# A change to a kernel

A Trainium2 kernel in raw Bass. Each change is traced through the code before it is run; then its result is given, and at the end why.

## The inputs

From the reference program:

~~~python
D_MODEL = 1024
BATCH = 1
SEQ = 256
DEPTH = 1
HEAD_DIM = 64
N_SWA_HEADS = 8
N_SWA_KV = 2
WINDOW = 128
BLOCK = 128
N_DSA_HEADS = 4
N_IDX_HEADS = 4
IDX_DIM = 64
TOPK_MAX = 256
N_MEM_HEADS = 4
MEM_LEN = 256
N_BRANCH = 3
D_FF = 4 * D_MODEL
ROPE_THETA = 10000.0
EPS = 1e-6
SWA_WIDTH = N_SWA_HEADS * HEAD_DIM
SWA_KV_WIDTH = N_SWA_KV * HEAD_DIM
DSA_WIDTH = N_DSA_HEADS * HEAD_DIM
MEM_WIDTH = N_MEM_HEADS * HEAD_DIM
IN_SPLITS = (SWA_WIDTH, SWA_KV_WIDTH, SWA_KV_WIDTH,
             DSA_WIDTH, HEAD_DIM, HEAD_DIM,
             N_IDX_HEADS * IDX_DIM, IDX_DIM, N_IDX_HEADS,
             MEM_WIDTH, N_BRANCH * D_MODEL)
D_IN = sum(IN_SPLITS)
DEPTH_2 = 2
N_A_LAYERS = DEPTH_2 // 2
N_B_LAYERS = DEPTH_2 - N_A_LAYERS
DN_ALPHA = (2.0 * DEPTH_2) ** 0.25
DN_BETA = (8.0 * DEPTH_2) ** -0.25
LN_EPS = 1e-5
FFN_DIM = int(math.ceil(8 * D_MODEL / 3 / 256)) * 256
SGU_HIDDEN = 4 * D_MODEL
SGU_HALF = SGU_HIDDEN // 2
SGU_GROUPS = 8
SGU_CHUNK = 128
N_HEADS = 16
def setup_inputs(seed=0):
    out = dict(first_inputs(seed))
    for name, value in second_inputs(seed + 1).items():
        if name != "x":
            out[name + "_2"] = value
    return out
def setup_inputs(seed=0):
    import zlib
    import numpy as np
    out = dict(_drawn_inputs(seed))
    spreads = {}
    factors = {'g_mix': 3.291,
     'b_gate': 8.0,
     'sinks': 23.624,
     'g_mem': 8.0,
     'g_mlp': 3.131,
     'g_final': 2.758,
     'rel_table_2': 4.062,
     'sgu_ln_g_2': 8.0,
     'sgu_ln_b_2': 51.02,
     'sgu_b_s_2': 4.737,
     'cmp_b1_2': 22.891}
    for name, (base, spread) in spreads.items():
        noise = np.random.default_rng([zlib.crc32(name.encode()), seed]).standard_normal(out[name].shape)
        drawn = base * np.exp(spread * noise) if base else spread * noise
        out[name] = jnp.asarray(drawn.astype(out[name].dtype))
    for name, factor in factors.items():
        out[name] = (out[name] * factor).astype(out[name].dtype)
    return out
~~~

## The kernel

This version passes the check below. Parts that the changes do not touch are left out, as marked.

~~~python
from contextlib import ExitStack
import numpy as np
import concourse.bass as bass
from concourse import mybir
F32 = mybir.dt.float32
I32 = mybir.dt.int32
BF16 = mybir.dt.bfloat16
F32R = mybir.dt.float32r
ACT = mybir.ActivationFunctionType
ALU = mybir.AluOpType
AX = mybir.AxisListType
P = 128
S = 256
NB = S // P
D = 1024
KT = D // P
# ... lines 17 to 29 left out
ALPHA = (2.0 * 2) ** 0.25
# ... lines 31 to 52 left out
V_GMIX, V_GMEM, V_GMLP, V_GFIN, V_LNG, V_LNB, V_BG, N_VEC = 0, 1, 2, 3, 4, 10, 16, 19
# ... lines 54 to 91 left out
def plan_tiles():
# ... lines 93 to 138 left out
    for seq, name in enumerate(names):
        if name[0] == "m":
            bank = name[1] % MLP_BODY
        elif name[0:2] == ("n", 2):
            bank = 2 + name[3]
        elif name[0] == "hm":
            bank = 3 - name[1]
        elif name[0] == "rel":
            bank = 3
        elif name[0] == "vec":
            bank = 5
        elif name == ("cr", 1):
            bank = 4
        elif name[0:2] == ("ch", 1):
            bank = 5 + name[2]
        elif name[0] == "ov" and name[1] < N_PAIR - 3:
# ... lines 155 to 166 left out
LAST = {("wout", 3), ("md", MLP_CHUNKS - 1), ("so", 7), ("wo", 3)} | {("w2", f, FFN_CHUNKS - 1) for f in range(N_FFN)}
# ... lines 168 to 183 left out
def by_token(name):
    if name[0] in ("w1", "w3"):
        return name[1] in TOK and name[2] == 0
    return name[0] in ("proj", "sv") or name in (("mu", 0), ("mu", 1), ("kv", KV_ORDER[0]), ("kv", KV_ORDER[1]))
def split_shift(q):
# ... lines 189 to 193 left out
    if name[0] in ("wout", "wo"):
# ... lines 195 to 206 left out
ACC_DONE = {2: ("wout", 3), 3: ("md", MLP_CHUNKS - 1), 4: ("w2", 0, FFN_CHUNKS - 1), 5: ("so", 7),
            6: ("w2", 1, FFN_CHUNKS - 1), 7: ("w2", 2, FFN_CHUNKS - 1), 8: ("wo", 3),
            9: ("w2", 3, FFN_CHUNKS - 1)}
ACC_NORM = {name: n for n, name in ACC_DONE.items()}
# ... lines 211 to 216 stand in the diff
    return (half, half + 2) if n < 2 else (2 * half, 2 * half + 1)
PAIRS = {}
for _s in MIX1:
    if _s[0] == "I":
        for _a in range(2):
            PAIRS[("I", 2 * _s[1] + _a)] = len(PAIRS)
    elif _s[0] == "S":
# ... lines 224 to 229 left out
def two_blocks(nc, t, out):
    ctx = ExitStack()
    with ctx:
        def sb(name, shape, dt=F32):
            return ctx.enter_context(nc.sbuf_tensor(name, shape, dt))
        def place(offset):
# ... lines 236 to 239 left out
        def sem(name):
            return ctx.enter_context(nc.semaphore(name))
        banks = [ctx.enter_context(nc.psum_tensor(f"bank{i}", [P, 512], F32)) for i in range(8)]
        acc = banks[4:8]
        score_banks = banks[4:7]
        o_bank = banks[7]
        place(128)
        ring = sb("ring", [P, SLOTS, UNIT])
        resid = sb("resid", [P, NB, D])
        xn = sb("xn", [P, NB, D])
        hT_hi = sb("hT_hi", [P, KT, S], F32R)
        hT_lo = sb("hT_lo", [P, KT, S], F32R)
        act_out = sb("act_out", [P, 4, 512])
        gain_rows = sb("gain_rows", [P, 2, D])
        gain_bc, bias_bc = gain_rows[:, 0, :], gain_rows[:, 1, :]
        place(128)
# ... lines 256 to 261 left out
        place(128)
# ... lines 263 to 266 left out
        place(192)
        split = sb("split", [P, SPLIT, 2, UNIT + SPARE], F32R)
        place(128)
# ... lines 270 to 274 left out
        eps = sb("eps", [P, 2])
        table = sb("table", [P, 1])
        stats = sb("stats", [P, NB, 4, 6])
        mv = sb("mv", [P, NB, 2])
        msq = sb("msq", [P, NB])
        sd = sb("sd", [P, NB])
# ... lines 281 to 288 left out
        best = sb("best", [P, 8])
        cmax = sb("cmax", [P, NH])
        csum = sb("csum", [P, NH])
        crcp = sb("crcp", [P, NH])
        pos_i = sb("pos_i", [P, NB], I32)
# ... lines 294 to 299 stand in the diff
            n = int(np.prod(shape))
            a = (arena if of is None else of)[:, at[0]:at[0] + n]
            at[0] += n
            if len(shape) == 1:
                return a
# ... lines 305 to 312 left out
        memt = take(at, NB, D, of=shared_rows)
        vec_rows = take(at, D, of=shared_rows)[0:N_VEC]
# ... lines 315 to 338 left out
        both_hT = (hT_hi, hT_lo)
# ... lines 340 to 374 left out
        unit_used = sem("unit_used")
        hi_ready = sem("hi_ready")
        split_ready = sem("split_ready")
        hT_rounded, hT_ready = sem("hT_rounded"), sem("hT_ready")
# ... lines 379 to 383 left out
        fills = sem("fills")
        gb_in = sem("gb_in")
        sgu_in = sem("sgu_in")
        cw2_in = sem("cw2_in")
        cmp_in, cmp_used = [sem(f"cmp_in{h}") for h in range(2)], sem("cmp_used")
# ... lines 389 to 394 stand in the diff
        roped_ready = sem("roped_ready")
        score_done = sem("score_done")
        score_read = [sem(f"score_read{i}") for i in range(3)]
        neg_ready, exp_ready, prob_ready = sem("neg_ready"), sem("exp_ready"), sem("prob_ready")
        pv_done, o_read = sem("pv_done"), sem("o_read")
# ... lines 400 to 413 left out
        dve_step, act_step, pool_step = sem("dve_step"), sem("act_step"), sem("pool_step")
        def bank_of(name):
            return banks[TILES[name][0]]
        def tile_ready(eng, name):
            eng.wait_ge(tile_done, TILES[name][2] + 1)
            return bank_of(name)
        def tile_copied(eng, name):
            eng.wait_ge(tile_read[TILES[name][0]], TILES[name][1] + 1)
        def frees(name):
            return tile_read[TILES[name][0]]
        def slot(name):
            return UNITS[name] % SLOTS
        def halves(q, n):
            place = split_slot(q)
            if place == EXTRA:
                return [r.rearrange("p k s -> p (k s)")[:, 0:n] for r in both_two]
            at = split_shift(q)
            return [split[:, place, part, at:at + n] for part in range(2)]
# ... lines 432 to 435 left out
            def link(ins):
                ins.then_inc(step, 1)
                count[0] += 1
                eng.wait_ge(step, count[0])
# ... lines 440 to 442 left out
        def attention(n):
            tiles = []
            if n < 2:
                for h in range(8):
                    kv, j = h // 4, h % 4
                    part = slice(64 * kv, 64 * kv + 64)
# ... lines 449 to 453 left out
            else:
                for b in range(NB):
                    for h in (0, 2, 1, 3):
                        part = slice(64 * (h % 2), 64 * (h % 2) + 64)
                        qs = slice(b * P, (b + 1) * P)
# ... lines 459 to 487 left out
        def _(sp):
            for b in range(NB):
                sp.dma_start(resid[:, b, :], t["x"][0, b * P:(b + 1) * P, :]).then_inc(x_in[b], 16)
# ... lines 491 to 498 left out
            mu = t["w_mlp_in"][0].rearrange("(k p) c -> p k c", p=P)
# ... lines 500 to 600 left out
            sp.wait_ge(unit_used, UNITS[("w2", 1, FFN_CHUNKS - 1)] + 1)
# ... lines 602 to 610 left out
            for b in range(NB):
                for h in range(2):
                    sp.wait_ge(xn_ready, 4 * 9 + 2 * b + h + 1)
                    sp.dma_start(out[0, b * P:(b + 1) * P, h * 512:(h + 1) * 512],
                                 resid[:, b, h * 512:(h + 1) * 512]).then_inc(stored, 16)
            sp.wait_ge(stored, 16 * 4)
        @block.tensor
        def _(pe):
# ... lines 619 to 622 left out
            def settle(ins):
                if owed[0]:
                    ins.then_inc(unit_used, owed[0])
# ... lines 626 to 663 left out
            def branch(o, unit, k0, ks, cols, at):
                for k in range(ks):
                    for w, a, start, stop in passes(k, ks - 1):
# ... lines 667 to 669 left out
            def down_half(unit, act, b):
                for k in range(2):
                    for w, a, _, _ in passes(k, 1):
                        for h in range(2):
                            ins = mm(acc[b * 2 + h][:, :], act(a, k)[:, b * P:(b + 1) * P],
                                     unit[w][:, k, h * 512:(h + 1) * 512], False, False)
                            settle(ins)
                return ins
            def down_split(unit, act):
                for b in range(NB):
                    ins = down_half(unit, act, b)
# ... lines 681 to 689 stand in the diff
                            settle(ins)
                    return ins
                add(0, 0, 0)
                add(0, 0, 1)
                units.append(last())
                add(1, 0, 0).then_inc(half_done, 1)
                add(1, 0, 1).then_inc(half_done, 1)
# ... lines 697 to 706 stand in the diff
                o = open_tile(("n", n, b, h))
                for k in range(4):
                    ins = turn(o[:, k * P:(k + 1) * P], rows[:, b, (h * 4 + k) * P:(h * 4 + k + 1) * P])
                    if k == 0:
# ... lines 711 to 716 left out
            def down_all(kind, n):
                def unit(i):
                    have((kind, i))
                    if kind == "wout":
# ... lines 721 to 725 left out
            def clear_acc():
                nil = zeros[:, :].bitcast(BF16)
                for a in acc:
                    settle(mm(a[:, :], nil[:, 0:P], nil[:, 0:512], True, False))
            def keep_warm(n):
                nil = zeros[:, :].bitcast(BF16)
                for _ in range(n):
                    settle(mm(acc[0][:, :], nil[:, 0:P], nil[:, 0:512], True, True))
# ... lines 734 to 775 left out
            for b in range(NB):
                o = open_tile(("mv", b))
# ... lines 778 to 799 left out
            tile_copied(pe, ("mv", 1))
# ... lines 801 to 806 left out
                tiles = [open_pair(("I", 2 * half + a)) for a in range(2)]
# ... lines 808 to 1302 left out
            down_half(unit, rows, 1).then_inc(unit_used, 1)
# ... lines 1304 to 1307 left out
        def _(act):
            link = chained(act, act_step)
            act.dma_start(const[:, 0:P], t["consts"][:, 0:P]).then_inc(ident_in, 16)
            for row, n, src in ((V_GMIX, 1, t["g_mix"]), (V_GMEM, 1, t["g_mem"]), (V_GMLP, 1, t["g_mlp"]),
# ... lines 1312 to 1314 left out
                                (V_BG, 3, t["b_gate"].rearrange("a (r d) -> (a r) d", d=D))):
# ... lines 1316 to 1318 left out
            def round_unit(name, i=None, offset=0):
                u, q = UNITS[name] + offset, SPLITS[name] + offset
                n = width(name)
                free = split_free(name) if i is None else i * BODY + (u - SPLIT + 1)
                act.wait_ge(arrived[u % SLOTS], (0 if i is None else i * (16 * BODY // SLOTS)) + arrival(u))
                if i is not None or free:
                    act.wait_ge(unit_used, free)
                if name == ("wout", 3):
                    act.wait_ge(unit_used, UNITS[("pdm", 1)] + 1)
                elif name == ("so", 7):
                    act.wait_ge(hid_ready, MLP_CHUNKS + FFN_CHUNKS + 8)
                act.activation(halves(q if i is None else q + BODY, n)[0], ring[:, u % SLOTS, 0:n],
# ... lines 1331 to 1338 stand in the diff
            def gain(n, b, h):
                if n == 1 and b == 0:
                    act.wait_ge(hT_ready, 4)
                name = ("n", n, b, h)
                o = tile_ready(act, name)
                for k in range(4):
                    kt = 4 * h + k
                    g = colv[:, kt * N_VEC + n:kt * N_VEC + n + 1]
                    bias = colv[:, kt * N_VEC + V_LNB + n - 4:kt * N_VEC + V_LNB + n - 3] if n >= 4 else zeros[:, 0:1]
                    ins = act.activation(hT_tmp[:, kt, b * P:(b + 1) * P], o[:, k * P:(k + 1) * P], ACT.Identity,
                                         bias=bias, scale=g)
                ins.then_inc(frees(name), 1)
            def round_half(n, b, h):
                hi = both_two[0] if n == 1 else hT_hi
                tile_copied(act, ("n", n, b, h))
                act.activation(hi[:, 4 * h:4 * h + 4, b * P:(b + 1) * P], hT_tmp[:, 4 * h:4 * h + 4, b * P:(b + 1) * P],
                               ACT.Copy).then_inc(hT_rounded, 1)
# ... lines 1356 to 1366 left out
            def load_table(func):
                act.activation(table[:], eps[:, 0:1], func)
            def round_turned(n, b):
                for h in range(2):
                    o = tile_ready(act, ("n", n, b, h))
                    act.activation(hT_hi[:, 4 * h:4 * h + 4, b * P:(b + 1) * P],
                                   o[:, :].rearrange("p (k s) -> p k s", k=4), ACT.Copy).then_inc(hT_rounded, 1)
            def norm(n, between, after=None):
                load_table(ACT.Sqrt)
# ... lines 1376 to 1383 left out
            def copy_tile(name, dst, cols=S, scale=None):
                o = tile_ready(act, name)
                if scale is None:
                    ins = act.activation(dst, o[:, 0:cols], ACT.Copy)
                else:
                    ins = act.activation(dst, o[:, 0:cols], ACT.Copy, scale=scale)
                ins.then_inc(frees(name), 1)
            act.wait_ge(fills, 1)
            load_table(ACT.Sqrt)
# ... lines 1393 to 1415 left out
            for b in range(NB):
                copy_tile(("mv", b), vm[:, b, :])
            round_unit(("gate", 2))
            def gate(i, f):
                f += 2 * i
                o = tile_ready(act, ("g", f))
                row = (f % 8) * N_VEC + V_BG + f // 8
                act.activation(gate_tile(f), o[:, 0:S], ACT.Tanh, scale=0.5,
                               bias=colv[:, row:row + 1]).then_inc(frees(("g", f)), 1)
# ... lines 1425 to 1430 left out
            def exps(n):
# ... lines 1432 to 1435 left out
                for k, tile in enumerate(attention(n)):
                    s = probs_of(n)[:, k, 0:tile[2]]
                    ins = act.activation(s, s, ACT.Exp, bias=neg_max[:, m, k:k + 1], accum_out=row_sum[:, m, k:k + 1])
                ins.then_inc(exp_ready, 1)
            def copy_probs(n):
                tiles = attention(n)
                for p in range(4):
                    o = tile_ready(act, ("T", n, p))
# ... lines 1444 to 1448 left out
                    act.activation(dst, src, ACT.Copy).then_inc(frees(("T", n, p)), 1)
# ... lines 1450 to 1454 left out
            for s in ACT1:
                if s[0] == "G":
                    gate(*s[1:])
                elif s[0] == "R":
                    round_unit(s[1:])
                elif s[0] == "E":
                    exps(s[1])
                elif s[0] == "T":
# ... lines 1463 to 1465 left out
            round_unit(("pdm", 1))
            round_unit(("wout", 0))
            for ft in range(KT):
                act.wait_ge(merged_raw, ft + 1)
# ... lines 1470 to 1477 stand in the diff
            def mlp():
                first = ("mu", 1)
                seq = TILES[("m", 2)][2] + 1 - 2
                turns = (MLP_CHUNKS - 1) // MLP_BODY
# ... lines 1482 to 1484 left out
                def round_hidden(c):
                    o = tile_ready(act, ("hm", c))
# ... lines 1487 to 1509 left out
            def ffn(f, following, between=None):
# ... lines 1511 to 1520 left out
                if f in TOK:
# ... lines 1522 to 1525 left out
                    o = tile_ready(act, ("ht", f))
# ... lines 1527 to 1565 left out
            def gelu_v(i, b):
                o = tile_ready(act, ("sv", i, b))
                act.activation(vtok[:, b, i * UC:(i + 1) * UC], o[:, 0:S], ACT.Gelu).then_inc(frees(("sv", i, b)), 1)
# ... lines 1569 to 1578 left out
            for i in range(8):
                for f in range(2):
                    o = tile_ready(act, ("su", 2 * i + f))
                    act.activation(uT[:, 2 * i + f, :], o[:, 0:S], ACT.Gelu).then_inc(frees(("su", 2 * i + f)), 1)
                round_unit(mixer[i + 11])
                if i == 1:
                    for b in range(NB):
                        act.wait_ge(sgu_var, b + 1)
                        act.activation(sd[:, b:b + 1], mv[:, b, 1:2], ACT.Sqrt, bias=eps[:, 1:2]).then_inc(sgu_sd, 1)
# ... lines 1588 to 1594 left out
            def copy_values(s, b):
                o = tile_ready(act, ("kv", s, b))
                act.activation(vv[:, (s - 3) // 2 * NB + b, :, 0:HD], o[:, 0:S].rearrange("p (g d) -> p g d", g=NG),
                               ACT.Copy).then_inc(frees(("kv", s, b)), 1)
# ... lines 1599 to 1617 left out
            def compressed(s):
                for m in range(2):
                    o = tile_ready(act, ("ch", s, m))
                    act.activation(hidc[:, s, m, :, 0:N_CMP], o[:, 0:HD].rearrange("p (g i) -> p g i", g=NG)[:, :, 0:N_CMP],
                                   ACT.Gelu, bias=colv[:, V_B1 + 2 * s + m:V_B1 + 2 * s + m + 1]).then_inc(
                                       frees(("ch", s, m)), 1)
            def copy_raw(s):
                o = tile_ready(act, ("cr", s))
                act.activation(hid_tok[:, s, :], o[:, 0:S], ACT.Copy).then_inc(frees(("cr", s)), 1)
# ... lines 1627 to 1634 left out
            def copy_compressed():
# ... lines 1636 to 1640 left out
                ins.then_inc(frees(("ck",)), 1)
# ... lines 1642 to 1647 left out
            ins.then_inc(frees(("cv",)), 1)
            o = tile_ready(act, ("qg",))
            act.activation(nsa_gT, o[0:3 * NH, 0:S], ACT.Tanh, scale=0.5).then_inc(frees(("qg",)), 1)
            def queries(i):
                copy_tile(("q", i), qT[:, i, :], scale=HD ** -0.5)
            def pair_exps(i, pairs=range(4)):
                m = i % PROBS
                for p in pairs:
                    act.wait_ge(score_taken, 4 * i + p + 1)
                    for k in (2 * p, 2 * p + 1):
                        s = prob[pair_place(i)][:, k, 0:P * (p // 2 + 1)]
                        ins = act.activation(s, s, ACT.Exp, bias=neg_max[:, m, k:k + 1], scale=-1.0,
                                             accum_out=row_sum[:, m, k:k + 1])
                if p == 3:
                    ins.then_inc(exps_ready, 1)
            def pair_probs(i):
                for p in range(4):
                    o = tile_ready(act, ("pt", i, p))
                    w = P * (p // 2 + 1)
                    act.activation(probT[:, p].rearrange("p a k q -> p a (k q)")[:, :, 0:w],
                                   o[:, :].rearrange("p (a s) -> p a s", a=2)[:, :, 0:w],
                                   ACT.Copy).then_inc(frees(("pt", i, p)), 1)
# ... lines 1670 to 1673 left out
            def compressed_probs(c):
                o = tile_ready(act, ("ct", c))
                act.activation(pcT[:, 2 * c:2 * c + 2, :].rearrange("p g q -> p (g q)"), o[:, :],
                               ACT.Copy).then_inc(frees(("ct", c)), 1)
            def round_attended(i):
                if i == 0:
                    act.wait_ge(unit_used, UNITS[("q", 3)] + 1)
                o = tile_ready(act, ("ov", i))
                act.activation(hT_hi[:, i, :], o[:, 0:S], ACT.Copy).then_inc(attended_rounded, 1)
# ... lines 1683 to 1725 left out
        def _(dve):
            link = chained(dve, dve_step)
            dve.sem_inc(split_ready, AHEAD)
            def angles():
# ... lines 1730 to 1732 left out
                for b in range(NB):
                    ins = dve.tensor_scalar(ang[:, 0, b, :], freq, pos_f[:, b:b + 1], None, ALU.mult)
                link(ins)
                magic = 1.5 * 2.0 ** 23
                link(dve.tensor_scalar(ang[:, 1], ang[:, 0], 1.0 / (2 * np.pi), magic, ALU.mult, ALU.add))
                link(dve.tensor_scalar(ang[:, 1], ang[:, 1], magic, None, ALU.subtract))
                rest = 2 * np.pi
                for k in range(4):
                    part = float(np.round(rest * 2.0 ** (5 + 8 * k)) / 2.0 ** (5 + 8 * k)) if k < 3 else float(np.float32(rest))
                    rest -= part
                    link(dve.scalar_tensor_tensor(out=ang[:, 0], in0=ang[:, 1], scalar=-part, in1=ang[:, 0],
                                                  op0=ALU.mult, op1=ALU.add))
                pi = float(np.nextafter(np.float32(np.pi), np.float32(0)))
                link(dve.tensor_scalar(ang[:, 2], ang[:, 0], pi, -pi, ALU.min, ALU.max))
                link(dve.scalar_tensor_tensor(out=ang[:, 1], in0=ang[:, 2], scalar=-1.0, in1=ang[:, 2],
                                              op0=ALU.mult, op1=ALU.max))
                dve.tensor_scalar(ang[:, 3], ang[:, 1], -1.0, float(np.pi / 2), ALU.mult, ALU.add).then_inc(angle_ready, 1)
            def low_unit(name, i=None, offset=0):
                u, q = UNITS[name] + offset, SPLITS[name] + offset
                dve.wait_ge(hi_ready, (0 if i is None else i * BODY) + (q + 1))
                if i is None and ORDER[u - 1] in BY_POOL:
                    dve.wait_ge(split_ready, AHEAD + q)
                n = width(name)
                hi, lo = halves(q if i is None else q + BODY, n)
                dve.tensor_tensor(lo, ring[:, u % SLOTS, 0:n], hi.bitcast(F32), ALU.subtract).then_inc(split_ready, 1)
            def low_next(name, k):
                low_unit(ORDER[UNITS[name] + k])
            def norm_rows(n):
                src = memt if n == 1 else resid
                if n == 1:
                    dve.wait_ge(mem_in, 16)
                for b in range(NB):
                    if n == 0:
                        dve.wait_ge(x_in[b], 16)
                    for h in range(2):
                        ins = dve.bn_stats(stats[:, b, h, :], src[:, b, h * 512:(h + 1) * 512])
                    link(ins)
                    link(dve.bn_aggr(mv[:, b, :], stats[:, b, 0:2, :]))
                    dve.scalar_tensor_tensor(out=msq[:, b:b + 1], in0=mv[:, b, 0:1], scalar=mv[:, b, 0:1],
                                             in1=mv[:, b, 1:2], op0=ALU.mult, op1=ALU.add).then_inc(var_ready, 1)
                    dve.wait_ge(sd_ready, NB * n + b + 1)
                    link(dve.reciprocal(rstd[:, b:b + 1], sd[:, b:b + 1]))
# ... lines 1775 to 1778 left out
                    dve.tensor_scalar(xn[:, b, :], src[:, b, :], rstd[:, b:b + 1], None, ALU.mult).then_inc(xn_ready, 2)
            def norm_turned(n):
                hi, lo = both_two if n == 1 else both_hT
                def gain(h):
                    name = ("n", n, 1, h)
                    o = tile_ready(dve, name)
                    for k in range(4):
                        kt = 4 * h + k
                        g = colv[:, kt * N_VEC + n:kt * N_VEC + n + 1]
                        ins = dve.tensor_scalar(hT_tmp[:, kt, P:S], o[:, k * P:(k + 1) * P], g, None, ALU.mult)
                    ins.then_inc(frees(name), 1)
                def low(b, h):
                    cols, ks = slice(b * P, (b + 1) * P), slice(4 * h, 4 * h + 4)
                    if b and (h or n == 0):
                        tile_copied(dve, ("n", n, 1, h))
                    dve.wait_ge(hT_rounded, 2 * NB * n + 2 * b + h + 1)
                    dve.tensor_tensor(lo[:, ks, cols], hT_tmp[:, ks, cols], hi[:, ks, cols].bitcast(F32),
                                      ALU.subtract).then_inc(hT_ready, 1)
                low(0, 0)
                if n == 0:
                    gain(0)
                low(0, 1)
# ... lines 1801 to 1822 stand in the diff
                for h in range(2):
                    cols = slice(h * 512, (h + 1) * 512)
                    r, d = resid[:, b, cols], dst[:, b, cols]
                    if n < 4:
# ... lines 1827 to 1833 stand in the diff
                        dve.wait_ge(sd_ready, NB * n + b + 1)
                        link(dve.reciprocal(rstd[:, b:b + 1], sd[:, b:b + 1]))
                    if n < 4:
                        ins = dve.tensor_scalar(d, d, rstd[:, b:b + 1], None, ALU.mult)
                    else:
# ... lines 1839 to 1863 stand in the diff
            tile_copied(dve, ("vec",))
            half_bias = colv[:, 0:KT * N_VEC].rearrange("p (k v) -> p k v", v=N_VEC)[:, :, V_BG:V_BG + 3]
            link(dve.tensor_scalar(half_bias, half_bias, 0.5, None, ALU.mult))
            dve.sem_inc(cols_ready, 1)
            low_unit(("proj", 0))
# ... lines 1869 to 1880 left out
            def rope(c0, nh, places):
# ... lines 1882 to 1885 left out
                dve.tensor_tensor(tmp[0], x1, cos, ALU.mult)
                dve.tensor_tensor(tmp[1], x2, sin, ALU.mult)
                dve.tensor_tensor(tmp[2], x2, cos, ALU.mult)
                link(dve.tensor_tensor(tmp[3], x1, sin, ALU.mult))
                for half, (a, b, op) in enumerate(((0, 1, ALU.subtract), (2, 3, ALU.add))):
# ... lines 1891 to 1910 left out
            link(dve.tensor_scalar(wsc[:], proj[:, :, C_WI:C_WI + N_IDX], N_IDX ** -0.5 * HD ** -0.5, None, ALU.mult))
            def index():
                for h in range(N_IDX):
# ... lines 1914 to 1916 left out
                    for b in range(NB):
                        w = P * (b + 1)
                        s = isc[:, b, 0:w]
                        ins = dve.tensor_scalar(idx_tmp[:, 0:w] if h else s, o[:, b * S:b * S + w], 0.0,
                                                wsc[:, b, h:h + 1], ALU.max, ALU.mult)
# ... lines 1922 to 1926 left out
                        if h:
                            link(dve.tensor_tensor(s, s, idx_tmp[:, 0:w], ALU.add))
                for b in range(NB):
                    w = P * (b + 1)
                    link(dve.tensor_tensor(isc[:, b, 0:w], isc[:, b, 0:w], mask_causal[:, S - w:S], ALU.add))
# ... lines 1932 to 1939 left out
            def maxima(n, half):
# ... lines 1941 to 1944 left out
                for p in both(n, half):
# ... lines 1946 to 1948 left out
                    for a in range(2):
                        k = 2 * p + a
                        _, _, w, addend, scale, first = tiles[k][:6]
# ... lines 1952 to 1958 left out
                if n < 2:
                    link(ins)
                    ins = dve.tensor_tensor(sink_in[:, m], sinks[:], neg_max[:, m, :], ALU.add)
                ins.then_inc(neg_ready, 1)
            def normalize(n):
                m = prob_place(n)
                dve.wait_ge(exp_ready, n + 1)
                if n < 2:
                    link(dve.tensor_tensor(row_sum[:, m, :], row_sum[:, m, :], sink_exp[:, m], ALU.add))
                link(dve.reciprocal(row_rcp[:, m], row_sum[:, m, :]))
                for k, tile in enumerate(attention(n)):
                    s = probs_of(n)[:, k, 0:tile[2]]
                    ins = dve.tensor_scalar(s, s, row_rcp[:, m, k:k + 1], None, ALU.mult)
                    if k % 2:
                        ins.then_inc(prob_ready, 1)
            def low_out(n):
# ... lines 1975 to 1977 left out
                dve.tensor_tensor(lo, src, hi.bitcast(F32), ALU.subtract).then_inc(o_read, 1)
            dve.wait_ge(fills, 1)
            dve.wait_ge(sink_ld, 16)
            dve.wait_ge(unit_used, UNITS[("memkv", 1)] + 1)
# ... lines 1982 to 2013 left out
            def gated_branch(g, o):
                return dve.scalar_tensor_tensor(out=gate_tile(g), in0=gate_tile(g), scalar=1.0, in1=o,
                                                op0=ALU.add, op1=ALU.mult)
            def low_merged(ft):
                dve.wait_ge(merged_rounded, ft + 1)
                dve.scalar_tensor_tensor(out=hT_lo[:, ft, :], in0=gate_tile(ft), scalar=0.5,
                                         in1=hT_hi[:, ft, :].bitcast(F32), op0=ALU.mult,
                                         op1=ALU.subtract).then_inc(merged_ready, 1)
            tile_copied(dve, ("g", 7))
            for j in range(KT // 2):
                o = tile_ready(dve, ("mw", j))
                gated_branch(2 * j, o[:, 0:S])
                gated_branch(2 * j + 1, o[:, S:2 * S]).then_inc(frees(("mw", j)), 1)
                if j == 0:
                    low_unit(("pdm", 0))
            tile_copied(dve, ("g", 23))
            for ft in range(KT):
                o = tile_ready(dve, ("mg", ft))
                gated_branch(8 + ft, o[:, 0:S])
# ... lines 2033 to 2044 stand in the diff
                dve.tensor_copy(hi, raw).then_inc(hid_rounded, 1)
                dve.wait_ge(hid_rounded, tile)
                return dve.tensor_tensor(lo, raw, hi.bitcast(F32), ALU.subtract)
            def mlp():
                first = ("mu", 1)
                def hidden(c, i=None):
# ... lines 2051 to 2057 left out
                    dve.wait_ge(unit_used, t6 + (UNITS[first] - 2 * MLP_BODY + 2 + 2 * c))
                    dve.wait_ge(act_ready, t0 + (c + 1))
                    dve.tensor_tensor(hid[:, x, :], act_out[:, b, :], banks[b][:, :], ALU.mult).then_inc(tile_read[b], 1)
                    dve.wait_ge(tile_read[b], turn + (held + 1))
                    split_hidden(t0 + (c + 1 - 2), (hid[:, x, :], hid_hi[:, x], hid_lo[:, x])).then_inc(hid_ready, 1)
                def by_tokens(c):
# ... lines 2064 to 2066 left out
                    dve.tensor_tensor(hid[:, c, :], act_out[:, bank, :], banks[bank][:, :], ALU.mult).then_inc(frees(name), 1)
                def low_hidden(c):
                    o = tile_ready(dve, ("hm", c))
                    dve.wait_ge(ht_rounded, c + 1)
                    dve.tensor_tensor(hid_lo[:, c].rearrange("p f s -> p (f s)"), o[:, :],
                                      hid_hi[:, c].rearrange("p f s -> p (f s)").bitcast(F32),
                                      ALU.subtract).then_inc(frees(("hm", c)), 1)
# ... lines 2074 to 2086 left out
                o = tile_ready(dve, ("rel",))
                dve.tensor_copy(rel_out, o[:, 0:N_REL]).then_inc(frees(("rel",)), 1)
# ... lines 2089 to 2103 left out
            def ffn(f, following):
# ... lines 2105 to 2107 left out
                def by_tokens(b):
                    bank = TILES[("f", f, 0, b)][0]
                    dve.wait_ge(act_ready, base + b + 1)
                    dve.scalar_tensor_tensor(out=hid_tok[:, b, :], in0=act_out[:, bank, 0:S], scalar=0.5,
                                             in1=banks[bank][:, S:2 * S], op0=ALU.mult,
                                             op1=ALU.mult).then_inc(tile_read[bank], 1)
                def low_hidden():
                    o = tile_ready(dve, ("ht", f))
                    dve.wait_ge(ht_rounded, 2 + sorted(TOK).index(f) + 1)
                    dve.tensor_tensor(hid_lo[:, 0].rearrange("p f s -> p (f s)"), o[:, :],
                                      hid_hi[:, 0].rearrange("p f s -> p (f s)").bitcast(F32),
                                      ALU.subtract).then_inc(frees(("ht", f)), 1)
                    tile_copied(dve, ("ht", f))
                    dve.sem_inc(hid_ready, 1)
                def hidden(c, ft, i=None):
# ... lines 2123 to 2129 left out
                    if ft == 0:
                        dve.wait_ge(unit_used, t6 + (UNITS[first] - 3 * FFN_BODY + 3 + 3 * c))
                    dve.wait_ge(act_ready, t4 + (base + 2 * c + ft + 1))
                    raw = hid[:, ft, 0:S]
                    dve.scalar_tensor_tensor(out=raw, in0=act_out[:, b, 0:S], scalar=0.5, in1=banks[b][:, S:2 * S],
                                             op0=ALU.mult, op1=ALU.mult).then_inc(tile_read[b], 1)
# ... lines 2136 to 2179 left out
            def v_stats(b):
# ... lines 2181 to 2184 left out
                dve.bn_aggr(mv[:, b, :], stats[:, b, :, :]).then_inc(sgu_var, 1)
# ... lines 2186 to 2191 left out
            for b in range(NB):
# ... lines 2193 to 2201 left out
                dve.tensor_tensor(vtok[:, b, :], vtok[:, b, :], sgu_b, ALU.add).then_inc(v_ready, 1)
            low_unit(rest_units.pop(0))
            def gated(i):
                if i >= MLP_BODY:
                    dve.wait_ge(unit_used, UNITS[("so", i - MLP_BODY)] + 1)
                for ft in (2 * i, 2 * i + 1):
# ... lines 2208 to 2210 left out
                    bias = bs_bc[:, ft // 2 * P:(ft // 2 + 1) * P].unsqueeze(1).to_broadcast([P, NB, P])
                    dve.tensor_tensor(raw.rearrange("p (b s) -> p b s", s=P), o[:, 0:S].rearrange("p (b s) -> p b s", s=P),
                                      bias, ALU.add).then_inc(frees(("mix", ft)), 1)
# ... lines 2214 to 2267 left out
            def compressed_maxima(c):
# ... lines 2269 to 2275 left out
                ins.then_inc(frees(("cs", c)), 1)
# ... lines 2277 to 2279 left out
                dve.tensor_tensor(v, v, cmax[:].unsqueeze(2).to_broadcast([P, NH, N_CMP]),
                                  ALU.subtract).then_inc(cscore_ready, 1)
# ... lines 2282 to 2306 left out
            def low_attended(i):
                dve.wait_ge(attended_rounded, i + 1)
                o = tile_ready(dve, ("ov", i))
                dve.tensor_tensor(hT_lo[:, i, :], o[:, 0:S], hT_hi[:, i, :].bitcast(F32),
                                  ALU.subtract).then_inc(frees(("ov", i)), 1)
# ... lines 2312 to 2316 left out
            dve.wait_ge(unit_used, UNITS[("w2", 2, FFN_CHUNKS - 1)] + 1)
# ... lines 2318 to 2321 left out
            dve.tensor_scalar(nsa_g.rearrange("p b c -> p (b c)"), o[:, 0:NB * 3 * NH], 1.0, 0.5,
                              ALU.add, ALU.mult).then_inc(frees(("qt",)), 1)
# ... lines 2324 to 2364 left out
        def _(pool):
            link = chained(pool, pool_step)
            def low_unit(name):
                q, u = SPLITS[name], UNITS[name]
                hi, lo = halves(q, UNIT)
                pool.wait_ge(hi_ready, q + 1)
                pool.wait_ge(split_ready, AHEAD + q)
                pool.tensor_tensor(lo, ring[:, u % SLOTS, :], hi.bitcast(F32), ALU.subtract).then_inc(split_ready, 1)
# ... lines 2373 to 2375 left out
            pool.memset(eps[:, 1:2], LN_EPS).then_inc(fills, 1)
# ... lines 2377 to 2392 left out
            for ft in range(KT):
                pool.wait_ge(gated_parts, ft + 1)
                link(pool.tensor_tensor(gate_tile(ft), gate_tile(ft), gate_tile(8 + ft), ALU.add))
                pool.tensor_tensor(gate_tile(ft), gate_tile(ft), gate_tile(16 + ft), ALU.add).then_inc(merged_raw, 1)
# ... lines 2397 to 2487 left out
~~~

## The check

Each version is built for the chip and then run in the instruction-level simulator with its race detector on. The run must end, and the outputs must be finite and agree with the reference within bounds. A version can fail by a data race, a semaphore race, a deadlock, NaN or inf, wrong values, a read of memory that it has not written, or a refusal by the build. The simulator fills memory that was never written with NaN and refuses most reads of bytes that still belong to an earlier tile.

## Change 1, to the kernel above

~~~diff
--- before.py
+++ after.py
@@ -211,6 +211,8 @@
 REL_PARTS = 8
 def rounded_before(f):
     return MLP_CHUNKS - 2 + sum(2 * FFN_CHUNKS - (2 if g in TOK else 0) for g in range(f)) + (16 if f else 0)
+def vars_before(n):
+    return NB * (n if n < 2 else n - 2)
 def gain_loads(n):
     return 16 * (n - 1) if n < 4 else 16 * (2 * n - 4)
 def both(n, half):
@@ -294,6 +296,8 @@
         pos_f = sb("pos_f", [P, NB])
         trig = sb("trig", [P, 2, NB, 32])
         ang = sb("ang", [P, 4, NB, 32])
+        squares = sb("squares", [P, NB, 2])
+        mean_part = sb("mean_part", [P, NB])
         probT = act_out[:].rearrange("p a (x k q) -> p a x k q", x=2, k=2)
         hT_tmp = act_out[:].rearrange("p a (x s) -> p (a x) s", x=2)
         def take(at, *shape, of=None):
@@ -389,6 +393,7 @@
         rel_wide_ready, rel_stored, rel_back = (
             sem("rel_wide_ready"), sem("rel_stored"), [sem(f"rel_back{i}") for i in range(2)])
         cols_ready = sem("cols_ready")
+        rows_added = sem("rows_added")
         var_ready, sd_ready, xn_ready = sem("var_ready"), sem("sd_ready"), sem("xn_ready")
         ht_rounded = sem("ht_rounded")
         angle_ready, trig_ready = sem("angle_ready"), sem("trig_ready")
@@ -681,9 +686,9 @@
                 ins.then_inc(unit_used, 1)
             def down_last(before, last, n):
                 units = [before]
-                def add(u, b, h):
+                def add(u, b, h, ks=range(2)):
                     unit, act = units[u]
-                    for k in range(2):
+                    for k in ks:
                         for w, a, _, stop in passes(k, 1):
                             ins = mm(acc[b * 2 + h][:, :], act(a, k)[:, b * P:(b + 1) * P],
                                      unit[w][:, k, h * 512:(h + 1) * 512], False, stop and u == 1)
@@ -697,10 +702,11 @@
                 add(0, 1, 0)
                 add(1, 1, 0).then_inc(half_done, 1)
                 add(0, 1, 1).then_inc(unit_used, 1)
-                if n < 9:
-                    for h in range(2):
+                for h in range(2):
+                    if n < 9:
                         turn_rows(n, 0, h)
-                add(1, 1, 1).then_inc(unit_used, 1)
+                    ins = add(1, 1, 1, (h,))
+                ins.then_inc(unit_used, 1)
             def turn_rows(n, b, h):
                 rows = xn if n == 2 else resid
                 pe.wait_ge(xn_ready, 4 * n + 2 * b + h + 1)
@@ -1331,8 +1337,21 @@
                                ACT.Copy).then_inc(hi_ready, 1)
             def round_next(name, k):
                 round_unit(ORDER[UNITS[name] + k])
+            def square_rows(n, b):
+                for h in range(2):
+                    act.wait_ge(rows_added, 4 * (n - 2) + 2 * b + h + 1)
+                    ins = act.activation(act_out[:, 2 * b + h, :], resid[:, b, h * 512:(h + 1) * 512], ACT.Square,
+                                         accum_out=squares[:, b, h:h + 1])
+                link(ins)
+                link(act.activation(mean_part[:, b:b + 1], squares[:, b, 1:2], ACT.Identity, scale=1.0 / D,
+                                    bias=eps[:, 0:1]))
+                act.activation(sd[:, b:b + 1], squares[:, b, 0:1], ACT.Sqrt, scale=1.0 / D,
+                               bias=mean_part[:, b:b + 1]).then_inc(sd_ready, 1)
             def deviation(n, b):
-                act.wait_ge(var_ready, NB * n + b + 1)
+                if n in (2, 3):
+                    square_rows(n, b)
+                    return
+                act.wait_ge(var_ready, vars_before(n) + b + 1)
                 src = msq[:, b:b + 1] if n < 4 else mv[:, b, 1:2]
                 act.activation(sd[:, b:b + 1], src, ACT.Sqrt,
                                bias=eps[:, 0:1] if n < 4 else eps[:, 1:2]).then_inc(sd_ready, 1)
@@ -1470,8 +1489,9 @@
                 act.activation(hT_hi[:, ft, :], gate_tile(ft), ACT.Copy, scale=0.5).then_inc(merged_rounded, 1)
                 if ft in (3, 4, 5):
                     round_unit(("wout", ft - 2))
-            for name in (("mu", 0), ("mu", 1)):
-                round_unit(name)
+                elif ft == 6:
+                    round_unit(("mu", 0))
+            round_unit(("mu", 1))
             def activate(b, done, func, cols):
                 act.wait_ge(tile_done, done)
                 act.activation(act_out[:, b, 0:cols], banks[b][:, 0:cols], func).then_inc(act_ready, 1)
@@ -1801,22 +1821,29 @@
                 gain(1)
                 low(1, 0)
                 low(1, 1)
-            def add(n, b, h):
+            def add_rows(n, b, h):
                 if b and h:
                     dve.wait_ge(unit_used, UNITS[ACC_DONE[n]] + 1)
                 else:
                     dve.wait_ge(half_done, 3 * (n - 2) + 2 * b + h + 1)
                 r = resid[:, b, h * 512:(h + 1) * 512]
-                link(dve.scalar_tensor_tensor(out=r, in0=r, scalar=ALPHA if n >= 4 else 1.0, in1=acc[2 * b + h][:, :],
-                                              op0=ALU.mult, op1=ALU.add))
-                link(dve.bn_stats(stats[:, b, h, :], r))
+                ins = dve.scalar_tensor_tensor(out=r, in0=r, scalar=ALPHA if n >= 4 else 1.0, in1=acc[2 * b + h][:, :],
+                                               op0=ALU.mult, op1=ALU.add)
+                if n < 4:
+                    ins.then_inc(rows_added, 1)
+                else:
+                    link(ins)
+            def add_stats(n, b, h):
+                if n >= 4:
+                    link(dve.bn_stats(stats[:, b, h, :], resid[:, b, h * 512:(h + 1) * 512]))
+            def add(n, b, h):
+                add_rows(n, b, h)
+                add_stats(n, b, h)
             def finish(n, b):
-                ins = dve.bn_aggr(mv[:, b, :], stats[:, b, 0:2, :])
                 if n < 4:
-                    link(ins)
-                    ins = dve.scalar_tensor_tensor(out=msq[:, b:b + 1], in0=mv[:, b, 0:1], scalar=mv[:, b, 0:1],
-                                                   in1=mv[:, b, 1:2], op0=ALU.mult, op1=ALU.add)
-                ins.then_inc(var_ready, 1)
+                    dve.wait_ge(rows_added, 4 * (n - 2) + 2 * b + 2)
+                else:
+                    dve.bn_aggr(mv[:, b, :], stats[:, b, 0:2, :]).then_inc(var_ready, 1)
                 if b == 0:
                     dve.wait_ge(gb_in, gain_loads(n))
                 dst = xn if n == 2 else resid
@@ -1827,7 +1854,7 @@
                         link(dve.tensor_tensor(d, r, gain_bc[:, cols], ALU.mult))
                     else:
                         if h == 0:
-                            dve.wait_ge(var_ready, NB * n + b + 1)
+                            dve.wait_ge(var_ready, vars_before(n) + b + 1)
                         link(dve.scalar_tensor_tensor(out=d, in0=r, scalar=mv[:, b, 0:1], in1=gain_bc[:, cols],
                                                       op0=ALU.subtract, op1=ALU.mult))
                     if h == 0:
@@ -1839,25 +1866,28 @@
                         ins = dve.scalar_tensor_tensor(out=d, in0=d, scalar=rstd[:, b:b + 1], in1=bias_bc[:, cols],
                                                        op0=ALU.mult, op1=ALU.add)
                     ins.then_inc(xn_ready, 1)
-            def low_turned(n, b):
-                for h in range(2):
-                    name = ("n", n, b, h)
-                    dve.wait_ge(hT_rounded, 4 * n + 2 * b + h + 1)
-                    o = tile_ready(dve, name)
-                    place = (slice(None), slice(4 * h, 4 * h + 4), slice(b * P, (b + 1) * P))
-                    dve.tensor_tensor(hT_lo[place], o[:, :].rearrange("p (k s) -> p k s", k=4),
-                                      hT_hi[place].bitcast(F32), ALU.subtract).then_inc(frees(name), 1)
+            def low_turned(n, b, h):
+                name = ("n", n, b, h)
+                dve.wait_ge(hT_rounded, 4 * n + 2 * b + h + 1)
+                o = tile_ready(dve, name)
+                place = (slice(None), slice(4 * h, 4 * h + 4), slice(b * P, (b + 1) * P))
+                dve.tensor_tensor(hT_lo[place], o[:, :].rearrange("p (k s) -> p k s", k=4),
+                                  hT_hi[place].bitcast(F32), ALU.subtract).then_inc(frees(name), 1)
             def norm(n):
                 add(n, 0, 0)
                 add(n, 0, 1)
                 finish(n, 0)
-                add(n, 1, 0)
+                add_rows(n, 1, 0)
                 if n < 9:
-                    low_turned(n, 0)
+                    low_turned(n, 0, 0)
+                add_stats(n, 1, 0)
+                if n < 9:
+                    low_turned(n, 0, 1)
                 add(n, 1, 1)
                 finish(n, 1)
                 if n < 9:
-                    low_turned(n, 1)
+                    for h in range(2):
+                        low_turned(n, 1, h)
             norm_rows(0)
             o = tile_ready(dve, ("vec",))
             dve.tensor_copy(colv[:], o[:, 0:N_COLV]).then_inc(frees(("vec",)), 1)
@@ -2033,12 +2063,17 @@
                 gated_branch(16 + ft, o[:, S:2 * S]).then_inc(gated_parts, 1)
                 dve.wait_ge(gated_parts, ft + 1)
                 dve.sem_inc(frees(("mg", ft)), 1)
+                if ft == 5:
+                    low_unit(("wout", 1))
+                    low_unit(("wout", 2))
+                elif ft == 7:
+                    low_unit(("wout", 3))
                 if ft:
                     low_merged(ft - 1)
-                if ft in (1, 4, 6):
-                    low_unit(("wout", ft // 3))
+                if ft == 1:
+                    low_unit(("wout", 0))
             low_merged(KT - 1)
-            for name in (("wout", 3), ("mu", 0), ("mu", 1)):
+            for name in (("mu", 0), ("mu", 1)):
                 low_unit(name)
             def split_hidden(tile, at_hid):
                 raw, hi, lo = (x.rearrange("p f s -> p (f s)") if len(x.shape) == 3 else x for x in at_hid)
~~~

### Trace

1. Hunks in order.
- `vars_before` is new: count of `var_ready` increments before norm n.
- New SBUF `squares` [128,2,2] and `mean_part` [128,2], fp32.
- New semaphore `rows_added`.
- PE `down_last`: the last `add(1,1,1)` is cut into its k=0 and k=1 halves, placed after each `turn_rows(n,0,h)`.
- ACT: `square_rows` for n in (2,3) reads `resid`, writes `act_out`, `squares`, `mean_part` and `sd`. `deviation` routes to it.
- ACT: `("mu",0)` is rounded at ft 6.
- DVE `add` is split into `add_rows` and `add_stats`. For n<4 the `bn_stats`, `bn_aggr` and `msq` work goes away and `rows_added` is incremented instead. `finish` waits on `rows_added`.
- DVE `finish`: the n>=4 `var_ready` count changes.
- DVE `low_turned` is per h, and `norm` interleaves it.
- DVE: the low halves of `wout` move.

2. Counts of `var_ready`. Norms 0 and 1 increment it twice each through `norm_rows`, total 4. Norms 2 and 3 no longer do. Norm 4 waits for `vars_before(4)+1 = 2*2+1 = 5`, then 6. Norm 9 waits for 15 and 16. DVE and ACT use the same function, and norm 1 gives 3 and 4. The numbers meet the increments.

3. Counts of `rows_added`. DVE increments in the order (0,0), (0,1), (1,0), (1,1): 1 to 4 for n=2, 5 to 8 for n=3. ACT waits `4*(n-2)+2*b+h+1`, that is 1,2,3,4 and 5,6,7,8. `finish` waits `4*(n-2)+2*b+2`: 2 and 4, then 6 and 8. One engine increments, so each value has one meaning. The wait in `finish` also replaces the old `link` between the `scalar_tensor_tensor` that writes `r` and the later read of `r` on DVE.

4. Formula. Square with `accum_out` gives the two half sums. `mean_part` is s1/1024 + eps, and the Sqrt takes s0/1024 + `mean_part`. This equals the former mean² + var + eps. `link(ins)` after the h loop waits for the h=1 Square; the h=0 Square was issued earlier on ACT, whose queue the Trainium skill's tensor engine page calls strict FIFO. `squares` and `mean_part` are each written before they are read, and the second `link` covers `mean_part`. The pointer bias [128,1] is legal on ScalarE.

5. `act_out` as scratch: could DVE still be reading it? For n=3 the rows exist only after the accumulators are done, and those came from hidden units that DVE formed from `act_out` earlier in its own program. The wait on `rows_added` therefore follows those reads.

6. Does anything write `resid` while ACT squares it? The lines of `finish`, in order, are `dve.wait_ge(rows_added, ...)`, for b=0 `dve.wait_ge(gb_in, gain_loads(n))`, then `dst = xn if n == 2 else resid`, then for each h `r, d = resid[:, b, cols], dst[:, b, cols]` and, for n<4, `link(dve.tensor_tensor(d, r, gain_bc[:, cols], ALU.mult))`. Only after that, under `if h == 0:`, comes `dve.wait_ge(sd_ready, NB * n + b + 1)`.

7. Case n=2, b=0. `dst` is `xn`, so DVE reads `resid` and ACT reads `resid`. Two reads do not conflict, and the next write to these rows of `resid` is in norm 3, after `sd_ready` has been waited for. This case holds.

8. Case n=3, b=0. `dst` is `resid`, so the multiply is in place.
- DVE adds rows (0,0) and (0,1): `rows_added` reaches 5 and 6.
- ACT passes its wait for 5 and starts Square on `resid[:,0,0:512]`, then waits for 6 and squares `resid[:,0,512:1024]`.
- DVE in `finish(3,0)` waits for `rows_added` 6, which is its own increment, then `gb_in` 32, then writes `resid[:,0,0:512]`.
- ACT's first signal after the reads that DVE waits on is `sd_ready` 7, met only after this write.
The h=1 multiply comes after that wait and so follows both Squares. The h=0 multiply does not.

9. Could another wait order it? `gb_in` counts the gain DMA loads; the lines that issue them are left out. For b=1 that wait is absent anyway. There DVE waits for `rows_added` 8 and writes `resid[:,1,0:512]`, while ACT may read it from `rows_added` 7 on. Between 7 and the write, DVE runs `low_turned(3,0,0)` and `low_turned(3,0,1)`, `add(3,1,1)` and this wait. The `low_turned` waits are for `hT_rounded` of block 0, which ACT raises before its Square of (1,0), so it cannot stand for that Square, and `tile_ready(("n",3,0,h))` comes from PE. `add(3,1,1)` waits on PE through `unit_used`. None carries a signal from the Square of (1,0).

10. The old code had no such hazard: `bn_stats` read `r` on DVE with a `link`, and ACT read only `msq`. The removed statistics took the read onto another engine, while the in-place write kept its old place ahead of the `sd_ready` wait.

11. PE hunk. For n<9 the order is turn h=0, k=0, turn h=1, k=1. `add(1,1,1,(1,))` still has the stopping pass at k=1 and u=1, and `unit_used` rises once after it. The turns need `xn_ready` 4n+1 and 4n+2, which `finish(n,0)` gives without needing (1,1). With n=9 both halves run without turns. No cycle.

12. Moved low halves. At ft=5 DVE wants `wout` 1 and 2, rounded by ACT at ft 3 and 4. Those need `merged_raw` 4 and 5, fed by `gated_parts` already at 6. At ft=7 `wout` 3 needs ACT's ft 5, fed by `gated_parts` 6. The slot release count for `("mu",0)` at ft 6 lies in left-out lines and is not judged. `low_turned` for h=0 ahead of `add_stats` reads other bytes.

13. Weighing. Semaphore counts, values and scratch close. What remains is the write of `resid[:, b, 0:512]` by VectorE in `finish(3, b)` against ScalarE's Square reads of the same bytes, with no wait between. The missing order holds on every schedule, so the race detector should report it before the wrong mean square could show in the output. The forecast is a data race in norm 3.

Verdict before the run: it fails with a data race (chance of passing: 5 in 100).

### Result

The version failed with a data race.

~~~text
RaceCondition: Single-core race (core 0)
WRITE(resid) without proper synchronization with prior op READ(resid) which is Activation instruction #251, but this WRITE is only synchronized with Activation instructions through #248.
Prior Instruction I-9839 : ACT Activation wait:S[rows_added]>=5 out=[dt.float32@act_out_set:[[2048, 128], [1, 512]], dt.float32@squares_set:[[4, 128], [1, 1]]] in=[dt.float32@resid_set:[[2048, 128], [1, 512]], 0, 1, 0] func=ActivationFunctionType.Square 
Current Instruction I-11640 : DVE TensorTensor wait:S[gb_in]>=32 out=[dt.float32@resid_set:[[2048, 128], [1, 512]]] in=[dt.float32@resid_set:[[2048, 128], [1, 512]], dt.float32@gain_rows_set:[[2048, 128], [1, 512]]] op=AluOpType.mult  update:S[dve_step]++1
~~~

## Trying a fix

Step 8 found this fault: Activation #251, waiting for `rows_added` >= 5, is the Square of `resid[:, 0, 0:512]`, and the DVE TensorTensor behind `gb_in` >= 32 is the in-place multiply of `finish(3, 0)`. Step 9 has its twin at b=1. The `sd_ready` wait must precede the h=0 multiply in both.

~~~diff
--- before.py
+++ after.py
@@ -1843,4 +1843,6 @@
                 if n < 4:
                     dve.wait_ge(rows_added, 4 * (n - 2) + 2 * b + 2)
+                    if n == 3:
+                        dve.wait_ge(sd_ready, NB * n + b + 1)
                 else:
                     dve.bn_aggr(mv[:, b, :], stats[:, b, 0:2, :]).then_inc(var_ready, 1)
~~~

The Sqrt that raises `sd_ready` to 7 or 8 follows both Squares of its block through `link`, so both in-place multiplies now come after the reads. The same wait already stood after the h=0 multiply, and that multiply signals only `dve_step`, so moving it forward adds no cycle. Norm 2 writes `xn` and keeps its order. The remaining risk is a later fault hidden behind norm 3, such as the counts for norm 4 onward, which step 2 found to close. Chance of passing: 88 in 100.

The patched version passed the check.

The run confirms the forecast: the race is gone and no fault in norm 4 or later shows; the patched version was not run on a chip. The patch cures the fault. It is slightly wider than needed: the h=0 multiply needs only the h=0 Square, but now waits for both Squares and the Sqrt. Keeping norm 3's statistics on VectorE would be another cure. The b=1 wait was not tested alone.

## Why change 1 failed

The rule comes from the message and from the architecture page of the Trainium skill: engines run independently, and unsynchronised concurrent access to the same memory is a real hazard. A write must therefore wait for a signal given after the other engine's read.

In the kernel before the change `bn_stats` read `resid` on VectorE under `link`, and ScalarE read only `msq`. A chip could square already scaled values; not run.

The trace in hindsight. The forecast before the first run was right. Step 8 decided it, and the message names the pair it found. Step 9's b=1 race rests on the same missing wait but is not named by the message; the patched version orders both blocks, so its pass does not show that race separately. Step 5 argued the `act_out` scratch only for n=3. Step 7's n=2 case stands unchanged in the patched version. Step 12 left the slot release of `("mu", 0)` at ft 6 unjudged because its lines are left out; the patched version keeps that move and passed the check.

To carry over. When a statistic moves to another engine, look for any write of the same rows, in place or not, that precedes the first wait on that engine's result. A wait on the writer's own counter, or on a DMA that did not itself wait for the new read, does not order the write after that read.
